# A change to a kernel

A Trainium2 kernel in Tile. Each change is traced through the code before it is run; then its result is given, and at the end why.

## The inputs

From the reference program:

~~~python
D_MODEL = 1024
BATCH = 1
SEQ = 256
DEPTH = 2
DEEPNORM_ALPHA = (2 * DEPTH) ** 0.25
DEEPNORM_BETA = (8 * DEPTH) ** -0.25
LN_EPS = 1e-5
RMS_EPS = 1e-6
NUM_BUCKETS = 32
REL_MAX_DIST = 2048
REL_HEADS = 4
GDN_HEADS = 6
GDN_DK = 128
GDN_DV = 128
GDN_CONV = 4
GDN_CHUNK = 64
GDN_QK = GDN_HEADS * GDN_DK
GDN_V = GDN_HEADS * GDN_DV
SWA_CONFIGS = ((128, 1), (512, 4), (2048, 16))
SWA_GROUPS = len(SWA_CONFIGS)
SWA_HEADS = 4
SWA_HEAD_DIM = 64
SWA_BLOCK = 128
SWA_QKV = SWA_GROUPS * SWA_HEADS * SWA_HEAD_DIM
SWA_OUT = SWA_HEADS * SWA_HEAD_DIM
DIFF_HEADS = 4
DIFF_HEAD_DIM = 64
DIFF_QK = DIFF_HEADS * 2 * DIFF_HEAD_DIM
DIFF_V = DIFF_HEADS * 2 * DIFF_HEAD_DIM
Q_BLOCK = 128
GLA_HEADS = 4
GLA_DK = 64
GLA_DV = 128
GLA_GATE_RANK = 16
GLA_GATE_TAU = 16.0
GLA_CHUNK = 64
GLA_QK = GLA_HEADS * GLA_DK
GLA_V = GLA_HEADS * GLA_DV
D_FF = 2816
FFN_CONV = 3
EVEN_SIZES = (GDN_QK, GDN_QK, GDN_V, GDN_V, GDN_HEADS, GDN_HEADS, SWA_QKV, SWA_QKV, SWA_QKV)
N_MIXERS = 2
def setup_inputs(seed=0):
    out = dict(first_inputs(seed))
    for name, value in second_inputs(seed + 1).items():
        if name != "x":
            out[name + "_2"] = value
    return out
def setup_inputs(seed=0):
    import zlib
    import numpy as np
    out = dict(_drawn_inputs(seed))
    spreads = {}
    factors = {'gdn_norm_w': 3.852,
     'diff_lambda': 3.701,
     'diff_norm_w': 2.851,
     'gla_b_gate': 3.303,
     'gla_norm_w': 3.129,
     'ffn_conv_b': 2.767,
     'ret_gn_g_2': 8.0,
     'router_b_2': 4.097}
    for name, (base, spread) in spreads.items():
        noise = np.random.default_rng([zlib.crc32(name.encode()), seed]).standard_normal(out[name].shape)
        drawn = base * np.exp(spread * noise) if base else spread * noise
        out[name] = jnp.asarray(drawn.astype(out[name].dtype))
    for name, factor in factors.items():
        out[name] = (out[name] * factor).astype(out[name].dtype)
    return out
~~~

## The kernel

This version passes the check below. Parts that the changes do not touch are left out, as marked.

~~~python
import math
from contextlib import ExitStack, contextmanager
from itertools import zip_longest
import numpy as np
import concourse.bass as bass
import concourse.tile as tile
from concourse import mybir
F32 = mybir.dt.float32
F32R = mybir.dt.float32r
I32 = mybir.dt.int32
BF16 = mybir.dt.bfloat16
U8 = mybir.dt.uint8
# ... lines 13 to 17 left out
P = 128
S = 256
NT = S // P
D = 1024
KD = D // P
# ... lines 23 to 29 left out
SWA_H = 4
GRP = 3
RET_H = 8
N_EXP = 16
NX = 7
NW, NQ, NR = 6, 8, 6
# ... lines 36 to 38 left out
def _consts():
# ... lines 40 to 72 left out
    off, cols, pos = {}, [], 0
    for n, a in parts.items():
        a = np.asarray(a, f)
        off[n] = (pos, a.shape[1])
# ... lines 77 to 91 left out
    oh = (bk[None, :] == np.arange(32)[:, None]).astype(f)
# ... lines 93 to 95 left out
    def __init__(self, gen, slot, ready=None, done=None):
        self.gen, self.slot, self.ready, self.done = gen, slot, ready, done
class Net:
    AHEAD_L = 5
    AHEAD_S = 2
    def __init__(self, ctx, tc, T, log=None):
# ... lines 102 to 110 left out
        self.wp = e(tc.tile_pool(name="wp", bufs=NW))
# ... lines 112 to 115 left out
        self.wq = self.wr = self.lnlast = None
        self.n = 0
        self.flip = 0
# ... lines 119 to 131 left out
    def segment(self, ny):
        with self.tc.tile_pool(name=self.nm("hl"), bufs=3) as self.hl, \
                self.tc.tile_pool(name=self.nm("yp"), bufs=ny) as self.yp, \
                self.tc.tile_pool(name=self.nm("lp"), bufs=1) as self.lp, ExitStack() as self.xps:
# ... lines 136 to 139 left out
    def nm(self, s):
        self.n += 1
        return f"{s}_{self.n}"
# ... lines 143 to 156 left out
    def drive(self, filler=None, chains=(), per=1):
        pend, active = list(chains), []
        alive = filler is not None
        def fill(n):
            nonlocal alive
            for _ in range(n):
# ... lines 163 to 170 left out
        while True:
            busy = {c.slot for c in active}
            for c in list(pend):
                if c.slot not in busy and (c.ready is None or c.ready()):
                    c.it = c.gen()
# ... lines 176 to 184 left out
            for c in list(active):
                try:
                    next(c.it)
# ... lines 188 to 194 left out
    def work(self, items):
        items = list(items)
        while items:
            for it in items:
                if it[0] is None or it[0]():
                    items.remove(it)
                    yield from it[1]()
# ... lines 202 to 211 left out
    def bank(self):
        return self.pmm.tile([P, 512], F32, tag="mm", name=self.nm("ps"))
    def psum_phase(self, **tags):
        assert sum(tags.values()) <= 5
        self.pcn = tags
        return self.tc.tile_pool(name=self.nm("pph"), bufs=1, space=PSUM)
    def cb(self, tag):
        return self.pc.tile([P, 512], F32, tag=tag, bufs=self.pcn[tag], name=self.nm("pc"))
    def copy(self, out, in_):
        self.flip ^= 1
        if self.flip:
# ... lines 223 to 233 left out
    def ordered(self, *engines):
        bb = self.nc.cur_bb.bb.instructions
        n = len(bb)
        yield
        last = {}
        for i in list(bb[n:]):
            if i.engine in engines:
                if i.engine in last:
                    self.tc.add_manual_dep(
                        i, last[i.engine],
                        mybir.DependencyInfo(mybir.DependencyClass.NoSync, mybir.DependencyReason.DATA),
                        reason="ordered")
                last[i.engine] = i.name
# ... lines 247 to 256 left out
    def cols_of(self, pool, r, n, m, tag):
        ps = self.bank()
# ... lines 259 to 265 left out
    def wload(self, src, shape, ring="w"):
        i = self.li
        self.li += 1
        if self.rec:
            at = src if isinstance(src, tuple) else (src.tensor.name, src.offset, [list(a) for a in src.ap])
            self.loads.append((at, shape, ring))
# ... lines 272 to 276 left out
    def _loads_to(self, i):
        while self.lnext <= min(i, len(self.loads) - 1):
            src, shape, ring = self.loads[self.lnext]
            if ring == "wq" and self.wq is None or ring == "wr" and self.wr is None:
# ... lines 281 to 284 left out
            pool = {"w": self.wp, "wq": self.wq, "wr": self.wr}[ring]
# ... lines 286 to 305 left out
    def _splits_to(self, last, j):
        if not self.rec:
            last = min(last, next(e for e in self.ends if e > j) - 1)
        while self.snext <= last:
# ... lines 310 to 330 left out
    def mm3(self, ps, lh, ll, rh, rl, first, last):
        mm = self.nc.tensor.matmul
        mm(ps, lh, rh, start=first, stop=False)
        mm(ps, lh, rl, start=False, stop=False)
        mm(ps, ll, rh, start=False, stop=last)
# ... lines 336 to 339 left out
    def build_xT(self, xn, cols=None, fill=None):
        nc = self.nc
        xh, xl = self.newxT()
        with self.tc.tile_pool(name=self.nm("bx"), bufs=2) as bp:
            for t in range(NT):
                if fill is not None:
                    self.drive(fill[t])
                for b in range(0, KD, 4):
                    ps = self.bank()
                    for j in range(4):
                        nc.tensor.transpose(ps[:, j * P : j * P + P],
                                            xn[:, t, (b + j) * P : (b + j + 1) * P], self.ident)
# ... lines 352 to 370 left out
    def affine(self, out, in_, cols, k, on_act):
        a, b = cols[0][:, k : k + 1], cols[1][:, k : k + 1]
        if on_act:
            self.nc.scalar.activation(out, in_, AF.Identity, scale=a, bias=b)
        else:
            self.nc.vector.tensor_scalar(out, in_, a, b, op0=ALU.mult, op1=ALU.add)
    def projT(self, piece, cut, x, post):
        xh, xl = x
        ps = self.bank()[:, :S]
        wh, wl = self.wsplit(piece, cut)
        ps = ps[: wh.shape[2]]
# ... lines 382 to 387 left out
    def projN(self, piece, c, x, post, first=False):
        xh, xl = x
        pss = [self.bank()[:, :c] for _ in range(NT)]
# ... lines 391 to 393 left out
        if first:
# ... lines 395 to 412 left out
    def toT(self, nat, blocks, out):
        nc = self.nc
        for b in blocks:
            ps = self.bank()
# ... lines 417 to 422 left out
    def outproj(self, wd, ys, acc, n):
        last = []
        for a in range(0, n, 2):
            w = self.wload(wd[a * P : (a + 2) * P, :].rearrange("(k p) c -> p k c", p=P), [P, 2, D])
            for k in range(2):
                if a + k < n - 3:
                    yield from self.outk(w, k, ys[a + k], acc, a + k == 0)
                else:
                    last.append((w, k, ys[a + k]))
        yield from self.outlast(last, acc)
    def outk(self, w, k, y, acc, first):
        wh, wl = self.wsplit(w, lambda v: v[:, k : k + 1, :])
        for t in range(NT):
            for h in range(2):
                self.out1(wh, wl, y, acc, t, h, first, False)
                yield
    def out1(self, wh, wl, y, acc, t, h, first, last):
        self.mm3(acc[t][h], y[0][:, t * P : t * P + P], y[1][:, t * P : t * P + P],
                 wh[:, 0, h * 512 : h * 512 + 512], wl[:, 0, h * 512 : h * 512 + 512], first, last)
    def outlast(self, ks, acc):
        self.AHEAD_S = 0
        ws = [self.wsplit(w, lambda v, k=k: v[:, k : k + 1, :]) for w, k, _ in ks]
        del self.AHEAD_S
        for t in range(NT):
            for h in range(2):
                for i, (_, _, y) in enumerate(ks):
                    self.out1(*ws[i], y, acc, t, h, False, i == len(ks) - 1)
                    yield
    def outproj_ln(self, wd, ys, x, gate=None):
        if gate is not None:
            self.xps.close()
            self.wqs = ExitStack()
            self.wq = self.wqs.enter_context(self.tc.tile_pool(
                name=self.nm("wq"), bufs=NQ, side=bass.opposite_side(self.tc.default_side)))
        with self.tc.tile_pool(name=self.nm("op"), bufs=1) as op, self.psum_phase(acc=4, x=1) as self.pc:
            if gate is not None:
                gate = self.ada_gate(op, gate)
            acc = self.newacc()
            self.drive(self.outproj(wd, ys, acc, len(ys)))
            if gate is not None and not self.rec:
                self._loads_to(self.li + NQ + NW - 1)
            self.ln(op.tile([P, NT, D], F32, name=self.nm("lnt")), x, acc, gate)
    def newacc(self, tags=("acc", "acc", "acc", "acc")):
        return [[self.cb(tags[2 * t + h]) for h in range(2)] for t in range(NT)]
    def init_rows(self, r):
# ... lines 468 to 470 left out
        for i, n in enumerate(("ln_g", "ln_b", "ln_g_2", "ln_b_2")):
            q.dma_start(r[32 * i : 32 * i + 32, 0, :], T[n].rearrange("i j (k c) -> (i j k) c", c=P))
        self.sel = self.cload(self.const, "sel")["sel"]
    def init_cols(self, r):
        nc = self.nc
        ps = self.bank()
        for i, n in enumerate((P, KD, 96)):
# ... lines 478 to 491 left out
        tt = self.nc.vector.tensor_tensor
# ... lines 493 to 501 left out
    def ln_fix(self, rows, x, s, i, j, c=0, n=D, ticks=None):
        nc = self.nc
        x = x[:, :, c : c + n]
        for m, op in ((0, ALU.mult), (1, ALU.add)):
            src = self.T[("ln_g", "ln_b")[m] + ("", "_2")[s]][i, j, c : c + n]
            self.bcast_dma(rows[:, m, :], src, nc.gpsimd)
        w = min(n, 512)
        for k, (a, m) in enumerate((a, m) for a in range(0, n, w) for m in range(2)):
            def step(a=a, m=m):
                v = x[:, :, a : a + w]
                nc.vector.tensor_tensor(v, v, rows[:, m : m + 1, a : a + w].to_broadcast([P, NT, w]),
                                        op=(ALU.mult, ALU.add)[m])
            if ticks is None:
                step()
            else:
                self.defer(step, ticks * (k + 1))
    def newx(self):
        return self.act.tile([P, NT, D], F32, tag="x", bufs=1, name=self.nm("x"))
    def ln_sums(self, tmp, x, acc, gate, paced, away):
# ... lines 521 to 523 left out
        st = [self.sm.tile([P, 2, 6], F32, tag="lnst", name=self.nm("lnst")) for _ in range(NT)]
        out = []
        def add(t, h):
            a = acc[t][h] if gate is None else tmp[:, t, q[h]]
# ... lines 528 to 530 left out
        def mul(t, h, away=False):
            o = tmp[:, t, q[h]]
            if gate is not None and away:
                nc.scalar.activation(o, acc[t][h], AF.Copy)
                nc.gpsimd.tensor_tensor(o, o, gate[:, q[h]], op=ALU.mult)
            elif gate is not None:
                V.tensor_tensor(o, acc[t][h], gate[:, q[h]], op=ALU.mult)
# ... lines 538 to 544 left out
        with self.ordered(V.engine):
# ... lines 546 to 566 left out
    def ln(self, tmp, x, acc, gate=None, end=None, paced=True):
        nc = self.nc
        mvs, rss = [], []
        sums = self.ln_sums(tmp, x, acc, gate, paced, end is not None)
# ... lines 571 to 575 left out
        if end is not None:
            (g, b), out = end
            V, G = nc.vector, nc.gpsimd
            for t, h in ((0, 1), (0, 0), (1, 0), (1, 1)):
                sl = slice(h * 512, h * 512 + 512)
                r, mv, rs = tmp[:, t, sl], mvs[t], rss[t]
                if (t, h) == (0, 1):
                    nc.scalar.activation(r, r, AF.Identity, scale=rs[:, 0:1], bias=rs[:, 1:2])
# ... lines 584 to 590 left out
        for t in range(NT):
            r, mv, rs = tmp[:, t, :], mvs[t], rss[t]
            a = nc.scalar.activation(x[:, t, :512], r[:, :512], AF.Identity, scale=rs[:, 0:1], bias=rs[:, 1:2])
# ... lines 594 to 596 left out
    def conv(self, out, ps, w, bias, width):
        nc = self.nc
        if bias is None:
            nc.scalar.activation(out, ps, AF.Copy, scale=w(width - 1))
        else:
            nc.scalar.activation(out, ps, AF.Identity, scale=w(width - 1), bias=bias)
# ... lines 603 to 606 left out
    def silu2(self, out, y, tmp):
        self.nc.scalar.activation(tmp, y, AF.Tanh, scale=0.5)
        self.nc.vector.scalar_tensor_tensor(out, tmp, 1.0, y, op0=ALU.add, op1=ALU.mult)
    def ffn(self, layer, xn, x):
        nc, T = self.nc, self.T
        wup = T["ffn_w_up"][layer].rearrange("(k p) (s c) -> p k s c", p=P, s=2)
        wdn = T["ffn_w_down"][layer].rearrange("(k p) c -> p k c", p=P)
        n2 = 2 * NFF
        with self.tc.tile_pool(name=self.nm("ffn"), bufs=2) as fp, self.psum_phase(acc=4, x=1) as self.pc:
            acc = self.newacc()
            ct = self.cols(fp, [(0, 3, T["ffn_conv_w"][layer].rearrange("j (b c) -> b j c", c=P)),
                                (3, 4, T["ffn_conv_b"][layer].rearrange("(b j c) -> b j c", c=P, j=1))],
                           n2, 4, "ffc")
            cw = fp.tile([P, 4, n2], F32, name="ffcw", bufs=1)
            nc.vector.tensor_copy(cw[:, :, :NFF], ct[:, :, :NFF])
            nc.vector.tensor_scalar(cw[:, :, NFF:], ct[:, :, NFF:], 0.5, None, op0=ALU.mult)
            def unit(f, ws):
# ... lines 624 to 626 left out
                def post(s, ps):
                    self.conv(ys[s], ps, lambda j: cw[:, j, s * NFF + f : s * NFF + f + 1],
                              cw[:, 3, s * NFF + f : s * NFF + f + 1], 3)
# ... lines 630 to 650 left out
            self.ln_fix(tmp, xn, 0, layer, 0, ticks=20)
            self.drive(work())
            self.ln(tmp, xn, acc)
    def rel_tiles(self, pool):
# ... lines 655 to 657 left out
        oh, line = tmp[:32, :384], tmp[:SWA_H, 384:]
# ... lines 659 to 661 left out
        nc.gpsimd.dma_start(oh, T["oh"])
# ... lines 663 to 667 left out
        ps = self.bank()
        nc.tensor.matmul(ps[:SWA_H, :384], rb, oh, start=True, stop=True)
# ... lines 670 to 673 left out
        for h in range(0, SWA_H, 2):
            src = bass.AP(tensor=base.tensor, offset=base.offset + 384 * h, ap=[[1, P], [384, 2], [1, 256]])
            nc.gpsimd.dma_start(hank[:, :512].rearrange("p (a b) -> p a b", a=2), src)
            for _ in range(8):
                yield
            ps = self.bank()
# ... lines 680 to 700 left out
    def even_mixer(self, xn, n_ada=0):
# ... lines 702 to 706 left out
        with tc.tile_pool(name="em", bufs=2) as gp, self.psum_phase(c0=2, c1=2, x=1) as self.pc:
# ... lines 708 to 710 left out
            for i, n in enumerate(("gdn_a_log", "gdn_dt_bias")):
# ... lines 712 to 716 left out
            x = self.build_xT(xn)
# ... lines 718 to 723 left out
            gs = {"c": c, "mk": mk, "nwh": nwh, "x": x, "win": win, "ab": ab,
                  "cw": self.cols_of(gp, row, 18, 4, "gcw")}
# ... lines 726 to 732 left out
            def head_proj(hp):
                ws = [self.wload(win[:, :, j * QK + hp * P : j * QK + hp * P + 2 * P], [P, KD, 2 * P])
                      for j in range(3)]
                for h in (hp, hp + 1):
                    s3[h] = [gp.tile([P, S], F32, tag=f"gy{j}", name=self.nm("gy")) for j in range(3)]
                    for j in range(3):
                        def post(ps, j=j, h=h):
                            y = s3[h][j]
                            self.conv(y, ps, lambda i: gs["cw"][:, i, j * H + h : j * H + h + 1], None, 4)
# ... lines 742 to 771 left out
            def swa_unit(h, t, last):
# ... lines 773 to 813 left out
                if last:
# ... lines 815 to 861 left out
    def gdn_scalars(self, mp, o_b, gs):
# ... lines 863 to 866 left out
        z = mp.tile([P, NT, 2 * H], F32, name="gz", bufs=1)
        ab = gs["ab"]
        ea = mp.tile([P, H], F32, name="ea", bufs=1)
        nc.scalar.activation(ea, ab[:, :H], AF.Exp)
        zT = mp.tile([2 * H, S], F32, name="gzT", bufs=1)
        yield from self.projT(w, lambda v: v, gs["x"], lambda ps: nc.vector.tensor_copy(zT, ps))
        self.flush()
        ps = self.bank()
# ... lines 875 to 878 left out
        g = mp.tile([P, NT, H], F32, name="g", bufs=1)
        gam = mp.tile([P, NT, H], F32, name="gam", bufs=1)
        beta = mp.tile([P, NT, H], F32, name="beta", bufs=1)
        u = mp.tile([P, NT, 2 * H], F32, name="gu", bufs=1)
# ... lines 883 to 885 left out
        pin(nc.scalar.activation(u, u, AF.Exp, scale=-1.0))
        pin(nc.scalar.activation(u, u, AF.Ln, bias=1.0))
        nc.vector.scalar_tensor_tensor(u, z, 0.0, u, op0=ALU.max, op1=ALU.add)
        pin(nc.scalar.activation(beta, u[:, :, :H], AF.Exp, scale=-1.0))
# ... lines 890 to 892 left out
        for _ in range(12):
            yield
        ps = self.bank()
# ... lines 896 to 899 left out
        eg = mp.tile([P, NT, H], F32, name="eg", bufs=1)
        nc.scalar.activation(eg, gam, AF.Exp)
        kd = mp.tile([P, H], F32, name="kdsc", bufs=1)
        nc.vector.tensor_tensor(kd, ps[:, 2 * H : 3 * H], gam[:, 0, :], op=ALU.subtract)
        nc.scalar.activation(kd, kd, AF.Exp)
        nb = mp.tile([P, NT, H], F32, name="nbeta", bufs=1)
        hb = mp.tile([P, NT, H], F32, name="hbeta", bufs=1)
        nbe = mp.tile([P, H], F32, name="nbe", bufs=1)
# ... lines 908 to 912 left out
    def gdn_head(self, gp, h, s3, gs):
        nc = self.nc
        tt, stt, ts = nc.vector.tensor_tensor, nc.vector.scalar_tensor_tensor, nc.vector.tensor_scalar
# ... lines 916 to 918 left out
        bank = lambda: self.cb(f"c{h % 2}")
        if h % 2 == 0:
            gs["on", h] = (gp.tile([P, NT, 2 * P], F32, tag="gon", name=self.nm("gon")),
                           self.sm.tile([P, NT, 2], F32, tag="goss", name=self.nm("goss")))
        on, ss = gs["on", h - h % 2]
        pqk = bank()
        pv = bank()
# ... lines 926 to 947 left out
        pT = bank()
# ... lines 949 to 957 left out
        pT2 = bank()
# ... lines 959 to 968 left out
        nc.scalar.activation(dd[:, 0], dd[:, 0], AF.Exp, scale=-1.0)
# ... lines 970 to 972 left out
        pk = bank()
# ... lines 974 to 984 left out
        ps = bank()
# ... lines 986 to 995 left out
        for lv in range(1, 7):
            ps = bank()
# ... lines 998 to 1002 left out
            ps = bank()
# ... lines 1004 to 1013 left out
        pd = bank()
# ... lines 1015 to 1019 left out
        pe = bank()
# ... lines 1021 to 1023 left out
        pd = bank()
# ... lines 1025 to 1027 left out
        pe = bank()
        mm(pe[:, :P], dt[:, 1, 1, :], vb[:, 1, :], start=True, stop=True)
        self.copy(dl[:, 1, :], pe[:, :P])
        po = bank()
# ... lines 1032 to 1041 left out
    def rms_gate(self, pool, on, ss, nw, n, gate, ys):
# ... lines 1043 to 1048 left out
        for t in range(NT):
# ... lines 1050 to 1053 left out
            if gate is not None:
                nc.gpsimd.tensor_tensor(on[:, t, :], on[:, t, :], gate[:, t, :], op=ALU.mult)
# ... lines 1056 to 1058 left out
    def odd_mixer(self, x, xn, n_ada=0):
# ... lines 1060 to 1062 left out
        tt, stt = nc.vector.tensor_tensor, nc.vector.scalar_tensor_tensor
        mm = nc.tensor.matmul
        act = nc.scalar.activation
        with tc.tile_pool(name="om", bufs=2) as op, self.psum_phase(d0=1, d1=1, g=3) as self.pc:
# ... lines 1067 to 1080 left out
            self.ln_fix(oo.rearrange("p a t c -> p a (t c)"), xn, 0, 0, 1, ticks=4)
# ... lines 1082 to 1112 left out
            def pT(off, dst, scale, flag, b0=0):
                for b in (b0,):
                    w = self.wload(win[:, :, off + b * P : off + b * P + 256], [P, KD, 256])
                    for j in range(2):
                        def post(ps, b=b, j=j):
# ... lines 1118 to 1120 left out
                            elif scale == 1.0:
                                self.copy(dst[:, b + j, :], ps)
                            else:
                                act(dst[:, b + j, :], ps, AF.Copy, scale=scale)
# ... lines 1125 to 1127 left out
            def pN(off, dst, flag, post1, b0):
                for b in (b0,):
                    w = self.wload(win[:, :, off + b * 256 : off + b * 256 + 256], [P, KD, 256])
# ... lines 1131 to 1139 left out
            def gla():
# ... lines 1141 to 1148 left out
                act(uf, uf, AF.Exp, scale=-1.0)
# ... lines 1150 to 1167 left out
                def decay(lv):
# ... lines 1169 to 1174 left out
                    act(dl, dl, AF.Exp, scale=-1.0)
# ... lines 1176 to 1204 left out
                for b in range(2):
                    act(ke[:, b, :], bv[:, b, 0, :], AF.Exp, scale=-1.0, bias=bv[:, b, 0, P - 1 : P])
# ... lines 1207 to 1301 left out
    def ada(self, n):
# ... lines 1303 to 1310 left out
        for _ in range(min(n, len(self.adaq))):
# ... lines 1312 to 1315 left out
            ps = self.bank()
# ... lines 1317 to 1330 left out
    def ada_gate(self, pool, i):
        g = pool.tile([P, D], F32, tag="adag", bufs=1, name=self.nm("adag"))
        return self.ada_gate_to(g, i)
    def ada_gate_to(self, g, i):
        for a in range(2):
            ps = self.bank()
            for b in range(4):
                self.nc.tensor.matmul(ps[:, b * P : b * P + P],
                                      self.adac[:, i, 16 + 4 * a + b : 17 + 4 * a + b].to_broadcast([P, P]),
                                      self.ident, start=True, stop=True)
            self.copy(g[:, a * 512 : a * 512 + 512], ps)
        return g
    def sb_attention(self, x, xn):
# ... lines 1344 to 1347 left out
        tt, stt = nc.vector.tensor_tensor, nc.vector.scalar_tensor_tensor
        ys = [None] * 8
        with tc.tile_pool(name="sb", bufs=2) as sp, self.psum_phase(z0=2, z1=2, o=1) as self.pc:
            one = lambda shape, nm: sp.tile(shape, F32, name=nm, bufs=1)
            c = self.cload(sp, "TriN", "negones")
            self.ln_fix(one([P, NT, D], "sbfix"), xn, 0, 1, 1, ticks=12)
# ... lines 1354 to 1360 left out
            def qk(i, b0):
                dst = (qT, kT)[i]
                w = self.wload(win[:, :, i * D + b0 * P : i * D + b0 * P + 256], [P, KD, 256])
                for b in (b0, b0 + 1):
                    def post(ps, b=b):
                        if i == 0:
                            act(dst[:, b, :], ps, AF.Copy, scale=0.125)
# ... lines 1368 to 1378 left out
            def pair(b):
                zs = [self.cb(f"z{b % 2}") for _ in range(2)]
# ... lines 1381 to 1386 left out
                for e in range(2):
# ... lines 1388 to 1391 left out
                    act(u, u, AF.Exp, scale=-1.0)
# ... lines 1393 to 1426 left out
    def rot_tables(self, pool):
# ... lines 1428 to 1440 left out
        def reduce(out, k, a, unit):
            ts(k, k, M, None, op0=ALU.add)
            ts(k, k, -M, unit, op0=ALU.add, op1=ALU.mult)
            for i, p in enumerate(parts):
# ... lines 1445 to 1448 left out
        for i, sh in enumerate((0.25, 0.0)):
# ... lines 1450 to 1457 left out
    def retention(self, x, xn):
# ... lines 1459 to 1461 left out
        mm, tt, ts = nc.tensor.matmul, nc.vector.tensor_tensor, nc.vector.tensor_scalar
        ys = [None] * 16
        with tc.tile_pool(name="rt", bufs=2) as rp, self.psum_phase(r=2, o=3) as self.pc:
            self.ln_fix(rp.tile([P, NT, D], F32, name="rtfix", bufs=1), xn, 1, 0, 1, ticks=20)
# ... lines 1466 to 1503 left out
            def pair(hp):
                q, k, v = st[hp, 0], st[hp, 1], st["v", hp]
                pss = [self.cb("r") for _ in range(2)]
# ... lines 1507 to 1566 left out
    def router(self, mp, hT):
        nc, T = self.nc, self.T
        tt, stt, ts = nc.vector.tensor_tensor, nc.vector.scalar_tensor_tensor, nc.vector.tensor_scalar
        red = nc.vector.tensor_reduce
        mm = nc.tensor.matmul
        E = N_EXP
        new = lambda n, *s: mp.tile([P, NT, *s], F32, tag="r_" + n, name=self.nm("r" + n), bufs=1)
        rw, rb, cst = self.moe_c
        ps = self.bank()
        for k in range(KD):
            q = (k % 4) * 32
            mm(ps[q : q + 32, :S], rw[:, k, :], hT[:, k, :], start=k < 4, stop=k >= 4, tile_position=(0, q))
        lT = mp.tile([P, S], F32, tag="pe", name=self.nm("rlT"), bufs=1)
        nc.vector.tensor_copy(lT, ps[:, :S])
        ps = self.bank()
# ... lines 1582 to 1589 left out
        tile = lambda n, *s, dt=F32: mp.tile([P, *s], dt, tag="r_" + n, name=self.nm("r" + n), bufs=1)
# ... lines 1591 to 1599 left out
        tt(v2, v2, lx, op=ALU.max)
# ... lines 1601 to 1605 left out
        tt(w2, v2, v1, op=ALU.subtract)
        nc.scalar.activation(w2, w2, AF.Exp)
        rk = cst["rk4"]
        def first(oh, v, m, r, n):
            b4 = lambda u: u[:, :, None].to_broadcast([P, n, 4])
            tt(oh, v, b4(m), op=ALU.is_ge)
            yield
            tt(oh, oh, rk[:, None, :].to_broadcast([P, n, 4]), op=ALU.mult)
            yield
            red(r, oh, axis=AX.X, op=ALU.max)
            yield
            tt(oh, oh, b4(r), op=ALU.is_equal)
            yield
        def groups():
# ... lines 1620 to 1629 left out
            yield from first(og, gs, gm, tile("gr", NT), NT)
        def members():
            yield from first(o1, l4, v1, tile("r1", G), G)
            stt(l4, o1, -BIG * 100.0, l4, op0=ALU.mult, op1=ALU.add)
            yield
            yield from first(o2, l4, v2, tile("r2", G), G)
# ... lines 1636 to 1647 left out
        for _ in zip_longest(members(), groups(), weights()):
# ... lines 1649 to 1654 left out
        tt(sel, sel, ob, op=ALU.mult)
        tt(o1, o1, one(w1), op=ALU.mult)
        tt(o2, o2, one(w2), op=ALU.mult)
        tt(o1, o1, o2, op=ALU.add)
        tt(c4, o1, ob, op=ALU.mult)
        ps = self.bank()
# ... lines 1661 to 1664 left out
        slot = new("slot", E)
        stt(slot, ps[:, : 2 * E].rearrange("p (t e) -> p t e", t=NT), 1000.0, s16(sel), op0=ALU.add, op1=ALU.mult)
        ts(slot, slot, -1000.0, None, op0=ALU.add)
        cnt = mp.tile([P, E], F32, name=self.nm("cnt"), bufs=1, tag="r_cnt")
        nc.vector.tensor_copy(cnt, ps[:, 2 * E : 3 * E])
        return slot, comb, cnt
    def last_expert(self, mp, cnt, slot, comb):
        nc = self.nc
        E = N_EXP
        tt, ts = nc.vector.tensor_tensor, nc.vector.tensor_scalar
        cst = self.moe_c[2]
        tile = lambda n, *s, dt=F32: mp.tile([P, *s], dt, tag="u_" + n, name=self.nm("u" + n), bufs=1)
        x, y, oh, mx = tile("x", E), tile("y", E), tile("oh", E), tile("mx", 1)
        ts(x, cnt, 64.0, None, op0=ALU.is_gt)
        tt(oh, x, cst["rk12"], op=ALU.mult)
# ... lines 1680 to 1682 left out
        ts(oh[:, E - 1 :], oh[:, E - 1 :], 0.5, None, op0=ALU.max)
        nc.vector.tensor_reduce(mx, oh, axis=AX.X, op=ALU.max)
        tt(oh, oh, mx.to_broadcast([P, E]), op=ALU.is_equal)
        ts(y, oh, -1.0, 1.0, op0=ALU.mult, op1=ALU.add)
        io = cst["iota64"][:, :E]
        ex, exi = tile("px", E), tile("pxi", E, dt=I32)
        so, cb, w = tile("pso", NT, E), tile("pcb", NT, E), tile("pw", NT, E)
        for v, o, t in ((io, ex, 1), (slot, so, NT), (comb, cb, NT)):
# ... lines 1691 to 1693 left out
            tt(w[:, :t], v, b(oh), op=ALU.mult)
# ... lines 1695 to 1697 left out
            tt(w[:, :t, :n], v[:, :, n:].to_broadcast([P, t, n]), oh[:, None, :n].to_broadcast([P, t, n]), op=ALU.mult)
            tt(o3[:, :, :n], o3[:, :, :n], w[:, :t, :n], op=ALU.add)
        nc.vector.tensor_copy(exi, ex)
        return oh, exi, x, so, cb
    def extra_units(self, mp, x, oh):
        nc = self.nc
        E = N_EXP
        G = nc.vector
        tt, ts = G.tensor_tensor, G.tensor_scalar
        io = self.moe_c[2]["iota64"]
        tile = lambda n, *s, dt=F32: mp.tile([P, *s], dt, tag="u_" + n, name=self.nm("u" + n), bufs=1)
        y = tile("y", E)
        ts(y, x, 1.0, None, op0=ALU.min)
        tt(y, y, oh, op=ALU.mult)
        tt(x, x, y, op=ALU.subtract)
        c = [tile("c0", E), tile("c1", E)]
        G.tensor_copy(c[0], x)
        s = 1
        while s < E:
            G.tensor_copy(c[1][:, :s], c[0][:, :s])
            tt(c[1][:, s:], c[0][:, s:], c[0][:, : E - s], op=ALU.add)
            c.reverse()
            s *= 2
        c = c[0]
        b = lambda v: v[:, None, :].to_broadcast([P, NX, E])
        iu = io[:, :NX, None].to_broadcast([P, NX, E])
        m, w = tile("m", NX, E), tile("w", NX, E)
        tt(m, b(c), iu, op=ALU.is_gt)
        tt(x, c, x, op=ALU.subtract)
        tt(w, b(x), iu, op=ALU.is_le)
        tt(m, m, w, op=ALU.mult)
        tt(x, x, oh, op=ALU.subtract)
        off, ex, exi = tile("off", NX), tile("ex", NX + 1), tile("exi", NX + 1, dt=I32)
        tt(w, m, b(x), op=ALU.mult)
        nc.vector.tensor_reduce(off, w, axis=AX.X, op=ALU.add)
        tt(off, off, io[:, :NX], op=ALU.subtract)
        ts(off, off, 64.0, -64.0, op0=ALU.mult, op1=ALU.add)
        tt(w, m, b(io[:, :E]), op=ALU.mult)
        nc.vector.tensor_reduce(ex[:, :NX], w, axis=AX.X, op=ALU.add)
        G.tensor_copy(ex[:, NX:], c[:, E - 1 :])
        G.tensor_copy(exi, ex)
        return m, off, exi
# ... lines 1740 to 1753 left out
    def moe(self, layer, xn, out=None):
        nc, T, tc = self.nc, self.T, self.tc
        tt, stt, ts = nc.vector.tensor_tensor, nc.vector.scalar_tensor_tensor, nc.vector.tensor_scalar
        mm = nc.tensor.matmul
        ia = 2 * layer + 1
        scale, shift = self.adac[:, ia, 8:16], self.adac[:, ia, :8]
        cols = self.ln_cols(1, layer, 0, ia)
        cst = self.moe_c[2]
        dram = [T[f"moe_w_{n}_2"][layer] for n in ("gate", "up", "down")]
        wg, wu, wd = (w.rearrange("e (k p) f -> e p k f", p=P) for w in dram)
        NP = N_EXP // 2
        with self.wqs, tc.tile_pool(name=self.nm("wr"), bufs=NR) as self.wr, \
                tc.tile_pool(name=self.nm("moe"), bufs=1) as mp, \
# ... lines 1767 to 1772 left out
            def ask(pr, m, e, a):
                nonlocal nload
                step, w = (4, 4, 2)[m], (wg, wu, wd)[m]
                if pr < 2:
                    src = w[2 * pr + e][:, a * step : a * step + step, :]
                else:
                    src = ("dynamic", layer, m, 2 * pr + e, a)
                i = self.wload(src, [P, step, w.shape[3]],
                               ring=("wq" if nload % NB < NQ else "w" if nload % NB < NQ + NW else "wr"))
# ... lines 1782 to 1784 left out
            for pr in range(NP):
                order += [(pr, 1), *([(pr + 1, 0)] if pr < NP - 1 else []), (pr, 2)]
# ... lines 1787 to 1792 left out
            shared = None
            def big(tag, shape, dt=F32, bufs=1):
                if shared is not None and tag in shared:
                    return shared[tag]
                t = mp.tile(shape, dt, tag=tag, name=self.nm(tag), bufs=bufs)
                if shared is not None:
                    shared[tag] = t
                return t
            hT = big("y", [P, KD, S])
            for t in range(NT):
                for b in range(0, KD, 4):
                    ps = self.bank()
                    for j in range(4):
                        nc.tensor.transpose(ps[:, j * P : j * P + P], xn[:, t, (b + j) * P : (b + j + 1) * P],
                                            self.ident)
                    for j in range(4):
                        self.affine(hT[:, b + j, t * P : t * P + P], ps[:, j * P : j * P + P], cols, b + j, j % 2)
            slot, comb, cnt = self.router(mp, hT)
            io = cst["iota64"]
            acc = self.newacc()
            extra, regs = {}, {}
            def expert_at(n, i):
                if (n, i) not in regs:
                    regs[n, i] = nc.values_load(extra[n][:1, i : i + 1], engines=[mybir.EngineType.SP],
                                                min_val=0, max_val=N_EXP - 1)
                return regs[n, i]
            def by_order():
                for i in range(4, N_EXP):
                    for m in range(3):
                        for a in range(2):
                            self.dyn["dynamic", layer, m, i, a] = lambda i=i, m=m, a=a: part(expert_at("pxi", i), m, a)
            fin = list(cols)
            def gather(so, cb, bufs=2):
                xs, pt = big("xs", [P, KD, P], bufs=bufs), big("pt", [P, S], F32R, bufs=3)
                cw = big("cw", [P, 1], bufs=2)
                pe = big("pe", [P, NT, 2, 64])
# ... lines 1829 to 1832 left out
                for a in range(2):
                    ps = self.bank()
                    for k in range(4):
                        for t in range(NT):
                            mm(ps[:, k * P : k * P + P], xn[:, t, (4 * a + k) * P : (4 * a + k + 1) * P],
                               pef[:, t, :], start=t == 0, stop=t == 1)
                    for k in range(4):
                        self.affine(xs[:, 4 * a + k, :], ps[:, k * P : k * P + P],
                                    fin, 4 * a + k, k % 2)
                ps = self.bank()
# ... lines 1843 to 1847 left out
                for e in range(2):
                    sl = slice(64 * e, 64 * e + 64)
                    ts(cw[sl], ps[sl, 256 + e : 257 + e], 0.5, None, op0=ALU.mult)
                self.copy(pt, ps[:, :S])
                return xs, pt, cw
            def weigh(y, pd, cw):
                nc.scalar.activation(y[:, 0, :], pd, AF.Copy, scale=cw)
                stt(y[:, 1, :], pd, cw, y[:, 0, :].bitcast(F32), op0=ALU.mult, op1=ALU.subtract)
            class Pair:
# ... lines 1857 to 1861 left out
                def slots(s):
                    so, cb = (slot, comb) if s.pr < 2 else (extra["so"], extra["cb"])
                    return gather(*(v[:, :, 2 * s.pr : 2 * s.pr + 2] for v in (so, cb)))
                def up(s, m, xs, ps):
                    wt = s.wt(m)
                    for k in range(KD):
                        for e in range(2):
                            mm(ps[64 * e : 64 * e + 64, :], xs[:, k, 64 * e : 64 * e + 64],
                               wt[2 * (k // 4) + e][:, k % 4, :], start=k == 0, stop=k == KD - 1)
                    return ps
                def down(s, hT, cw):
                    wt = s.wt(2)
                    y = big("y", [P, 2, 2, 512], F32R)
                    for hf in range(2):
                        ps = self.cb("x") if hf == 0 else self.bank()
                        for f in range(4):
                            for e in range(2):
                                mm(ps[64 * e : 64 * e + 64, :], hT[:, f * P + 64 * e : f * P + 64 * e + 64],
                                   wt[2 * (f // 2) + e][:, f % 2, hf * 512 : hf * 512 + 512],
                                   start=f == 0, stop=f == 3)
                        weigh(y[:, hf], ps, cw)
                    return y
                def scatter(s, pt, y, first=False):
                    for t in range(NT):
                        for hf in range(2):
                            for v in range(2):
                                i = mm(acc[t][hf], pt[:, t * P : t * P + P], y[:, hf, v, :],
                                       start=first and v == 0, stop=False)
                                tc.keep_in_program_order(i)
            class Unit(Pair):
                n = 256
                def __init__(s, u=None, wt=None):
                    s.u = u
                    s.wt = wt or (lambda m: [self.wtile(i) for i in pieces[NP - 1, m][1::2]])
                def slots(s):
                    if s.u is None:
                        so, cb = big("uso", [P, NT, 2]), big("ucb", [P, NT, 2])
                        last = slice(N_EXP - 1, N_EXP)
                        ts(so, extra["so"][:, :, last].to_broadcast([P, NT, 2]), -64.0, None, op0=ALU.add)
                        nc.vector.tensor_copy(cb, extra["cb"][:, :, last].to_broadcast([P, NT, 2]))
                        return gather(so, cb)
                    m, off = extra["m"], extra["off"]
                    w = big("uw", [P, 2, NT, N_EXP])
                    so, cb = big("uso", [P, NT, 2]), big("ucb", [P, NT, 2])
                    b = m[:, s.u : s.u + 1, :].to_broadcast([P, NT, N_EXP])
                    tt(w[:, 0], slot, b, op=ALU.mult)
                    tt(w[:, 1], comb, b, op=ALU.mult)
                    for i, o in enumerate((so, cb)):
                        nc.vector.tensor_reduce(o[:, :, 0], w[:, i], axis=AX.X, op=ALU.add)
                    ts(so[:, :, 0], so[:, :, 0], off[:, s.u : s.u + 1], None, op0=ALU.add)
                    for o in (so, cb):
                        nc.vector.tensor_copy(o[:, :, 1], o[:, :, 0])
                    return gather(so, cb)
                def up(s, m, xs, ps):
                    wt = s.wt(m)
                    for k in range(KD):
                        for e in range(2):
                            mm(ps[64 * e : 64 * e + 64, :256], xs[:, k, 64 * e : 64 * e + 64],
                               wt[k // 4][:, k % 4, 256 * e : 256 * e + 256], start=k == 0, stop=k == KD - 1)
                    return ps[:, :256]
                def down(s, hT, cw):
                    wt = s.wt(2)
                    y = big("yu", [P, 2, 512], F32R)
                    ps = self.cb("x")
                    for f in range(4):
                        for e in range(2):
                            c = (f % 2) * P + 64 * (f // 2)
                            mm(ps[64 * e : 64 * e + 64, :], hT[:, c : c + 64],
                               wt[f // 2][:, f % 2, e * 512 : e * 512 + 512], start=f == 0, stop=f == 3)
                    weigh(y, ps, cw)
                    return y
                def scatter(s, pt, y, last=False):
                    for t in range(NT):
                        for hf in range(2):
                            sl = slice(64 * hf, 64 * hf + 64)
                            for v in range(2):
                                i = mm(acc[t][hf], pt[sl, t * P : t * P + P], y[sl, v, :],
                                       start=False, stop=last and v == 1)
                                tc.keep_in_program_order(i)
            def gate(it, xs, ps):
                ps = it.up(0, xs, ps)
                h = big("h", [P, 512])[:, : it.n]
                self.silu2(h, ps, h)
                return h
            def flip(h):
                n = h.shape[1]
                ps = self.bank()
                for f in range(n // P):
                    nc.tensor.transpose(ps[:, f * P : f * P + P], h[:, f * P : f * P + P], self.ident)
                hT = big("hT", [P, 512])[:, :n]
                self.copy(hT, ps[:, :n])
                return hT
            def more(u):
                with tc.If(extra["n"] > u):
                    wt = {}
                    for m in range(3):
                        wt[m] = []
# ... lines 1959 to 1965 stand in the diff
                            wt[m].append(v)
                    it = Unit(u, wt.get)
                    xs, pt, cw = it.slots()
                    h = gate(it, xs, self.bank())
                    tt(h, h, it.up(1, xs, self.bank()), op=ALU.mult)
                    it.scatter(pt, it.down(flip(h), cw))
# ... lines 1972 to 1977 stand in the diff
                extra.update(zip(("oh", "pxi", "x", "so", "cb"), last))
                by_order()
# ... lines 1980 to 2019 stand in the diff
class _Recorded(Exception):
    pass
def network(tc, T, log):
    with ExitStack() as ctx:
        net = Net(ctx, tc, T, log)
        nc = net.nc
        x = net.newx()
        net.lnset("exp_and_others")
        for t in range(NT):
            nc.sync.dma_start(x[:, t, :], T["x"][0][t * P : t * P + P, :])
        with net.segment(8), tc.tile_pool(name="fst", bufs=1) as net.fst:
            ada2 = lambda: [net.ada(n) for n in N_ADA[2:]]
            for layer in range(2):
                if layer == 0:
                    ys = net.even_mixer(x, N_ADA[0])
                    net.outproj_ln(T["w_out_even"][0], ys, x)
                else:
                    ys = net.odd_mixer(xT, x, N_ADA[1])
                    net.outproj_ln(T["w_out_odd"][0], ys, x)
                xT = net.build_xT(x, net.ln_cols(0, layer, 0), ada2())
                net.ffn(layer, x, xT)
                if layer == 0:
                    xT = net.build_xT(x, net.ln_cols(0, layer, 1), ada2())
        mc = ctx.enter_context(tc.tile_pool(name="mc", bufs=1))
        net.moe_consts(mc)
        with net.segment(8):
            xT = net.build_xT(x, net.ln_cols(0, 1, 1, 0), [net.ada(n) for n in (4, 0, 2)])
            ys = net.sb_attention(xT, x)
            net.outproj_ln(T["sb_w_out_2"][0], ys, x, 0)
        net.moe(0, x)
        with net.segment(16):
            xT = net.build_xT(x, net.ln_cols(1, 0, 1, 2), [net.ada(n) for n in (6, 0, 48)])
            ys = net.retention(xT, x)
            net.outproj_ln(T["ret_w_out_2"][0], ys, x, 2)
        net.moe(1, x, T["out"][0].rearrange("(t p) d -> p t d", p=P))
        if net.rec:
            raise _Recorded((net.loads, net.splits, net.ends))
_CONSTS = {"cf": CF, "ci": CI, "oh": OH}
def kernel(**inputs):
    import concourse.bacc as bacc
    from concourse.bass_utils import run_bass_kernel_spmd
    arrays = {n: np.ascontiguousarray(a) for n, a in {**inputs, **_CONSTS}.items()}
    def build(log):
        nc = bacc.Bacc("TRN2", target_bir_lowering=False, num_devices=1)
        T = {
            n: nc.dram_tensor(f"in_{n}_dram", a.shape, mybir.dt.from_np(a.dtype), kind="ExternalInput").ap()
            for n, a in arrays.items()
        }
        T["out"] = nc.dram_tensor("out_0_dram", (1, S, D), F32, kind="ExternalOutput").ap()
        with tile.TileContext(nc) as tc:
            network(tc, T, log)
        return nc
    try:
        build(None)
    except _Recorded as r:
# ... lines 2075 to 2078 left out
~~~

## The check

Each version is built for the chip and then run in the instruction-level simulator with its race detector on. The run must end, and the outputs must be finite and agree with the reference within bounds. A version can fail by a data race, a semaphore race, a deadlock, NaN or inf, wrong values, a read of memory that it has not written, or a refusal by the build. The simulator fills memory that was never written with NaN and refuses most reads of bytes that still belong to an earlier tile. Tile gives a tile its slot at its first write; tiles of one tag take their slots in the order in which the code first writes them, while other ready work may be reordered; a deadlock over slots is found when the kernel is built.

## Change 1, to the kernel above

~~~diff
--- before.py
+++ after.py
@@ -1959,7 +1959,7 @@
                         for a in range(2):
                             k = (4, 4, 2)[m]
                             if ("w", m, a) not in shared:
-                                ring = self.wr if m < 2 else self.wq
+                                ring = self.wr if m < 2 else (self.wp, self.wq)[a]
                                 shared["w", m, a] = ring.tile([P, 2048], F32, tag="w", name=self.nm("wx"))
                             v = shared["w", m, a].rearrange("p (a b) -> p a b", a=k)
                             nc.sync.dma_start(v, part(expert_at("exi", u), m, a))
@@ -1972,6 +1972,27 @@
                     if u < NX - 1:
                         more(u + 1)
             its = [Pair(pr) for pr in range(NP)] + [Unit()]
+            def step(n):
+                nonlocal cur, h, back
+                it, last = its[n], n == NP
+                xs, pt, cw = cur
+                ps = it.up(1, xs, self.cb("x") if n else self.bank())
+                if n == NP - 2:
+                    extra["m"], extra["off"], extra["exi"] = self.extra_units(mp, extra["x"], extra["oh"])
+                tt(h, h, ps, op=ALU.mult)
+                if not last:
+                    cur = its[n + 1].slots()
+                if n == 0:
+                    for hf in range(2):
+                        self.ln_fix(big("xs", [P, KD, P], bufs=2).rearrange("p (m a) c -> p m (a c)", m=2),
+                                    xn, 1, layer, 0, hf * 512, 512)
+                    fin[:] = scale, shift
+                if n > 0:
+                    back[0].scatter(*back[1:], **({"first": True} if n == 1 else {}))
+                hT = flip(h)
+                if not last:
+                    h = gate(its[n + 1], cur[0], self.bank())
+                back = it, pt, it.down(hT, cw)
             with self.ordered(nc.tensor.engine):
                 cur = its[0].slots()
                 last = self.last_expert(mp, cnt, slot, comb)
@@ -1980,40 +2001,23 @@
                 ask_all(order[5:])
                 h = gate(its[0], cur[0], self.cb("x"))
                 back = None
-                for n, it in enumerate(its):
-                    last = n == NP
-                    xs, pt, cw = cur
-                    ps = it.up(1, xs, self.cb("x") if n else self.bank())
-                    if n == NP - 2:
-                        extra["m"], extra["off"], extra["exi"] = self.extra_units(mp, extra["x"], extra["oh"])
-                    tt(h, h, ps, op=ALU.mult)
-                    if not last:
-                        cur = its[n + 1].slots()
-                    if n == 0:
-                        for hf in range(2):
-                            self.ln_fix(big("xs", [P, KD, P], bufs=2).rearrange("p (m a) c -> p m (a c)", m=2),
-                                        xn, 1, layer, 0, hf * 512, 512)
-                        fin[:] = scale, shift
-                    if n > 0:
-                        back[0].scatter(*back[1:], **({"first": True} if n == 1 else {}))
-                    hT = flip(h)
-                    if not last:
-                        h = gate(its[n + 1], cur[0], self.bank())
-                    else:
-                        tail, grow = (self.wq.tile([P, 2048], F32, tag="w", name=self.nm("tail")) for _ in range(2))
-                        tail = tail.rearrange("p (t c) -> p t c", t=NT)
-                        self.ada_gate_to(grow, ia)
-                    back = it, pt, it.down(hT, cw)
+                for n in range(NP):
+                    step(n)
+            extra["n"] = nc.values_load(extra["exi"][:1, NX : NX + 1], min_val=0, max_val=NX)
+            yx = self.wr.tile([P, 2048], F32, tag="w", name=self.nm("yx"))
+            shared = {"yu": yx[:, :1024].bitcast(F32R).rearrange("p (v c) -> p v c", v=2), "h": yx[:, 1024:1536]}
+            more(0)
+            shared = None
+            with self.ordered(nc.tensor.engine):
+                step(NP)
+                tail, grow = (self.wq.tile([P, 2048], F32, tag="w", name=self.nm("tail")) for _ in range(2))
+                tail = tail.rearrange("p (t c) -> p t c", t=NT)
+                self.ada_gate_to(grow, ia)
             if out is not None:
                 gb = self.wr.tile([P, 2048], F32, tag="w", name=self.nm("gb")).rearrange("p (m c) -> p m c", m=2)
                 gb = [gb[:, m, :] for m in range(2)]
                 for m in range(2):
                     self.bcast_dma(gb[m], T[("ln_g_2", "ln_b_2")[m]][layer, 1, :], nc.sync)
-            extra["n"] = nc.values_load(extra["exi"][:1, NX : NX + 1], min_val=0, max_val=NX)
-            shared = {"yu": self.wr.tile([P, 2048], F32, tag="w", name=self.nm("yx"))[:, :1024].bitcast(F32R).rearrange(
-                "p (v c) -> p v c", v=2)}
-            more(0)
-            shared = None
             back[0].scatter(*back[1:], last=True)
             self.ln(tail, xn, acc, grow[:, :D], None if out is None else (gb, out), paced=False)
         self.wq = self.wr = None
~~~

### Trace

1. The diff, hunk by hunk.
 - Hunk 1: the two down-weight tiles of a conditional unit (`m == 2`) move from `self.wq` for both to `self.wp` for `a = 0` and `self.wq` for `a = 1`. Tag `"w"`, 2048 floats each.
 - Hunk 2: the loop body becomes `step(n)`, with `nonlocal cur, h, back`.
 - Hunk 3: `step(0..7)` run, then `values_load`, `yx` from `wr` (now also holding `"h"` at columns 1024:1536) and `more(0)`. Only then come `step(NP)`, `tail`, `grow` and `ada_gate_to`, followed by `gb` and the last scatter.

2. Names. Does `last` in `step` clobber the `last_expert` tuple? It is local to `step`, so `extra.update(zip(..., last))` still sees the tuple. `cur`, `h` and `back` are all assigned in `moe`, so `nonlocal` binds. `gate` and `more` have their own `h`. `ask` has its own local `step`. Closed.

3. State when `more(0)` begins. `step(7)` leaves `cur` = (xs8, pt8, cw8), `h` = gate output of `Unit()` and `back` = (pair 7, pt7, y7). All are read after the If.
 - Tag `h` has one buffer, still holding h8. `gate` in `more` calls `big("h", ...)`, and `shared` returns `yx[:, 1024:1536]`, so no second tile is asked for.
 - `yu` comes from `yx[:, :1024]`, which is [P, 2, 512]. The two views are disjoint.
 - `xs` has 2 buffers: xs8 is live and xs7's readers (gate and up of pair 7) are done.
 - `pt` has 3: pt7, pt8 and one new, since pt6 was read by the scatter in `step(7)`.
 - `cw` has 2: cw8 is live and cw7 is finished by `weigh`.
 - `pe`, `uso`, `ucb` and `hT` have one each. Their last readers are the gather of unit 8 and `down` of pair 7, both before the If. After the If `step(8)` asks for `hT` and `yu` from `mp`, with `shared` None.
 These close.

4. PSUM. The first scatter, with `first=True`, is in `step(1)`, so `acc` is started before `more(0)`. Conditional scatters use `start=False`. Pair 7's scatter now follows them with `first=False`, and unit 8's closes with `last=True`. The Trainium skill's PSUM page says that a matmul without `first_mm` adds where the bit is set, so the order of the addends changes only rounding. Tag `x` has one bank; `weigh` has read pair 7's use of it before `more`. Closed.

5. Weight slots, by number. Each (pair, m) has four pieces, so 8 pairs give 96 loads. The printed part of `order` ends ..., (6,1), (7,0), (6,2), (7,1), (7,2). That makes (7,0) loads 80..83, (6,2) 84..87, (7,1) 88..91 and (7,2) 92..95. `NB` is not printed; with three rings of 8, 6 and 6 in the expression `nload % NB < NQ + NW`, 20 is the consistent value. Then 80..87 go to `wq`, 88..93 to `wp`, and 94 and 95 to `wr`.
 `Unit` takes `pieces[NP - 1, m][1::2]`: up weights 89 and 91, down weights 93 and 95, if the list alternates e as `wt[2 * (k // 4) + e]` requires.

6. `wr`, 6 slots. Load 95 stays live across the If. `yx` takes 1 and the `m < 2` tiles take 4, giving 6 in all. 94 is released by `down` of pair 7. It fits exactly. `gb` follows `step(8)`, when slots are free. `wq`, 8 slots: gate weights 80..83 are last read by the gates in steps 6 and 7 (unit 8's included). One `wx`, `tail` and `grow` fit.

7. `wp`, 6 slots. It holds 88..93. Pair 7 finishes with 88 and 90 in `up(1)` and with 92 in `down`. Loads 89 and 91 are read by `it.up(1, ...)` of `step(NP)`, and 93 by its `down`. Both now come after `more(0)`. So three of the six slots stay occupied through the If, and three can be freed before it.

8. Who else wants `wp` in that interval? Loads run ahead: `AHEAD_L = 5`, and `_loads_to(i)` advances with `while self.lnext <= min(i, len(self.loads) - 1)` over one list recorded for the whole network. The bail-out visible there is for rings `"wq"` and `"wr"` when those pools are None. The default ring is `"w"`. For layer 0 the loads after number 95 belong to the next segment (retention), which are ring `"w"`. The call that applies `AHEAD_L` is in a left-out line. Whether it is in `wload` or in `wtile`, the final moe loads are asked by `ask_all(order[5:])` and their tiles read by `step(7)`, both before `more(0)`. So up to five next-segment tiles are requested from `wp`, with their first writes earlier in the code than the If.

9. Those five against the slots. Prefetched tiles 1, 2 and 3 can take 88, 90 and 92. Tiles 4 and 5 need two of 89, 91 and 93, released only by `step(NP)`. All five are read in the next segment, so none is given back sooner. The new `wx` in `wp` (`m == 2, a == 0`) is first written inside `more(0)`, after those five in code order. Tiles of one tag are first written in that order, so `wx` waits on tiles 4 and 5.

10. Does the wait close a cycle? `wx` needs prefetch tiles 4 and 5. They need the release of two of 89, 91 and 93. That release needs the matmuls of `step(NP)`, which stand after the If in the code. An If is scheduled as one discrete unit, and its contents cannot be interleaved with outside instructions. `step(NP)` also first writes its tile of the one-bank tag `x` after the block, whose `down` writes one before it. Even if `wx` could be reordered first, 5 prefetched + 3 live + 1 is 9 tiles over 6 slots. The If cannot finish before `step(NP)`, and `step(NP)` cannot start before the If.
 In the old order `step(8)` came before `more(0)`. All six `wp` slots were freed ahead of the If and the conditional tiles never touched `wp`, so no such cycle existed.

11. Remaining places. In layer 1 no loads follow, so `wp` has three free slots and `wx` fits. `values_load` of `exi` follows `extra_units` at `n == 6`, so its bytes are written. The second `self.ordered` block starts in the instruction block after the If, and the first ends before it; neither spans the branch. `tail` and `grow` are first written after the If and read by the final `ln`.

12. Weighing. Steps 3, 4 and 6 close the data side: values, PSUM and the `h`/`yu` overlay hold. The fault met first is in `wp` of layer 0: the last unit's weights are held across the If, prefetched tiles queue behind them, and a conditional tile stands behind both. It does not depend on the data and would be found when the kernel is built. The doubt is the left-out call that applies `AHEAD_L`; a prefetch that stopped at the end of the moe loads would let the version pass. The forecast is a slot deadlock.

Verdict before the run: it deadlocks (chance of passing: 35 in 100).

### Result

The version deadlocked.

~~~text
DeadlockException: Deadlock detected!
Tile w_2052_11586 (needed by I-11587, InstDMACopy from kernel.py::294) is waiting for a slot of tag 'w' of pool 'wp' (bufs=6); all of that tag's slots are held by w_2042_11566, w_2044_11570, w_2046_11574, w_2049_11580, w_2050_11582, w_2051_11584.
If the tiles on a line above must be live at the same time, raise bufs= for their tag or give some of them another tag.
  line 2080, in kernel: nc = build(log)
  line 2073, in build: with tile.TileContext(nc) as tc:
~~~

## Trying a fix

Steps 9 and 10. By suffix, `w_2042`, `w_2044`, `w_2046` are likely loads 89, 91, 93; `w_2049` to `w_2051` are 96 to 98, and waiting `w_2052` is 99, not `wx`. Moving `wx` alone leaves 3 + 5 over `bufs=6`; prefetch must be capped at two: 3 + 2 + 1.

~~~diff
--- before.py
+++ after.py
@@ -1999,4 +1999,5 @@
                 extra.update(zip(("oh", "pxi", "x", "so", "cb"), last))
                 by_order()
+                self.AHEAD_L = 2
                 ask_all(order[5:])
                 h = gate(its[0], cur[0], self.cb("x"))
@@ -2008,4 +2009,5 @@
             shared = {"yu": yx[:, :1024].bitcast(F32R).rearrange("p (v c) -> p v c", v=2), "h": yx[:, 1024:1536]}
             more(0)
+            del self.AHEAD_L
             shared = None
             with self.ordered(nc.tensor.engine):
~~~

With `AHEAD_L` at 2, `wp` carries 89, 91, 93, 96, 97 and the conditional `wx`: six of six. Loads 98 to 100 follow after the If, when `step(NP)` can free slots. The left-out call must read the limit through `self`, which is likely. `wr` is also exactly full, with 95, `yx` and four `wx`, so an unseen holder there could still deadlock. The data side held in the trace. Chance of passing: 77 in 100.

The patched version was refused by the build.

~~~text
DOES NOT COMPILE: [INTERNAL_ERROR] [NCC_INLA001] Unhandled exception with message: === BIR verification failed ===
Reason: Instruction output is consumed by FP32r matmult I-12712 but is not rounded to FP32r
Instruction: I-12676
Opcode: Activation
Instruction Source: (Activation: I-12676)Source Kernel "build:"File "kernel.py",line 608
Output index: 0
Argument AP:
Access Pattern: [[2048,128],[1,256]]
Offset: 1024
Memory Location: {yx_2185_12585}@SB<0,80896>(128x8192)#Internal DebugInfo: <yx_2185_12585||[128, 2048]>
~~~

### A second try, on top of the first

The slot deadlock is gone; the refusal is another fault, which it hid. Line 608 is the Tanh of `silu2`. Offset 1024 with 256 elements is the shared `"h"`, `yx[:, 1024:1536]`, that `gate` slices to `it.n`. The memory location named is the whole of `yx`, whose first 1024 columns are `yu`, read as `F32R` by the scatter matmul, likely I-12712. The views are disjoint, yet the output is held against a reader of the same location. `h` is plain `F32`, only multiplied and transposed. Change 1's `shared` line put both in one tile; before it `yx` held `yu` alone. `h` needs its own location. `wr` is full at 95, `yx` and four `wx`; in `wq` loads 80 to 87 are finished and one `wx` is due, so its eight slots have room.

~~~diff
--- before.py
+++ after.py
@@ -2007,5 +2007,6 @@
             extra["n"] = nc.values_load(extra["exi"][:1, NX : NX + 1], min_val=0, max_val=NX)
             yx = self.wr.tile([P, 2048], F32, tag="w", name=self.nm("yx"))
-            shared = {"yu": yx[:, :1024].bitcast(F32R).rearrange("p (v c) -> p v c", v=2), "h": yx[:, 1024:1536]}
+            hx = self.wq.tile([P, 2048], F32, tag="w", name=self.nm("hx"))
+            shared = {"yu": yx[:, :1024].bitcast(F32R).rearrange("p (v c) -> p v c", v=2), "h": hx[:, :512]}
             more(0)
             del self.AHEAD_L
~~~

`yx` again receives only the `F32R` writes of `weigh`, and `hx` feeds only elementwise work and plain transposes, so the rounding rule is met. `wq` holds `wx` and `hx` in the If and `tail` and `grow` after it, four of eight slots, with no space added. Building went past slot allocation and `wr` gains nothing. The simulator has not yet run this order, so a race or value fault remains the risk. Chance of passing: 86 in 100.

The patched version passed the check.

The run confirms the two patches together: with `AHEAD_L` at 2 and `hx` in `wq` the check passes, though the patched version was not run on a chip. They cure the slot cycle, and they cure the rounding refusal for the check. Given up, by the inferred numbering and count, is the prefetch of loads 98 to 100 ahead of the block; the lower limit also covers the moe loads asked after it is set. The cap guessed at a left-out call. "must be capped" is false: with `wx` in `wq`, the prefetch could wait past the If. "only multiplied and transposed" omits `silu2`'s Tanh and add.

## Why change 1 failed

The deciding rule, that tiles of one tag are first written in code order, is stated with the check. An If is scheduled as one unit, so a tile first written inside it cannot wait for a release that comes only after it. Before the change the conditional down tiles came only from `self.wq`, and the last unit ran before the If, so the prefetch could wait on `wp` without holding up the block.

The runs showed a second fault, with a rule of its own. The build asks that an output such as this Activation's, in a memory location read by an FP32r matmul, be rounded to FP32r. It goes by the whole tile, so disjoint columns do not separate a plain `F32` view from an `F32R` one. Before the change `h` had a tile of its own in `mp`.

On a chip. The build stops while the instructions are being ordered, so no program exists and nothing reaches a chip.

The trace in hindsight. Steps 7 to 10 decided the deadlock, and its cause is right.

Step 10 is false in "Even if `wx` could be reordered first, 5 prefetched + 3 live + 1 is 9 tiles over 6 slots". The five need not be held together: with that tile first, 3 live + 1 is 4 of 6, the If could finish and `step(NP)` would free the rest. Here the order within the tag closes the cycle, not that count.

Step 3 is right that the `h` and `yu` views are disjoint, but the build refuses them in one tile. So step 12 is false in that a prefetch that stopped at the end of the moe loads "would let the version pass": the refusal would still have come.

Step 8 rested on the left-out call that applies `AHEAD_L`, and step 5 inferred 20 for `NB`. The message shows a load waiting on `wp`, and the spacing of its names fits 20. That this load is a prefetched one is read from that numbering, and the cap on `AHEAD_L`, which alone removed the deadlock, bears it out. The count of five remains untested by it. The patched version passed with layer 1 built as well.

To carry over. When a conditional block draws a tile from a prefetch ring and a last reader of that ring moves behind the block, list the tiles of that tag first written earlier in code. Check that each of them, and each tile of that tag in the block, can get a slot without a release that comes only after the block. When a view is laid into a tile that an `F32R` matmul reads, check every writer of the whole tile.
